# A change to a kernel

A Trainium2 kernel in raw Bass. Each change is traced through the code before it is run; then its result is given, and at the end why.

## The inputs

From the reference program:

~~~python
D_MODEL = 1024
BATCH = 1
SEQ = 256
DEPTH = 2
A_HEADS = 8
A_HEAD_DIM = 64
A_ROT_DIM = A_HEAD_DIM // 4
A_WIDTH = A_HEADS * A_HEAD_DIM
MOBA_BLOCK = 256
MOBA_TOPK = 3
MOBA_Q_CHUNK = 16
B_HEADS = 8
B_NOPE_DIM = 64
B_ROPE_DIM = 32
B_QK_DIM = B_NOPE_DIM + B_ROPE_DIM
B_V_DIM = 64
B_WIDTH = B_HEADS * B_V_DIM
B_Q_RANK = 384
B_KV_RANK = 256
ATTN_Q_BLOCK = 128
ROPE_THETA = 500000.0
N_BRANCH = 2
EPS = 1e-6
NEG = -1e30
D_FF = 2816
N_EXPERTS = 8
EXPERT_TOPK = 2
N_DENSE = (DEPTH + 1) // 2
N_MOE = DEPTH // 2
IN_SPLITS = (A_WIDTH, A_WIDTH, A_WIDTH, B_Q_RANK, B_KV_RANK, B_ROPE_DIM, N_BRANCH * D_MODEL)
IN_WIDTH = sum(IN_SPLITS)
SPLIT_IDX = tuple(int(v) for v in np.cumsum(IN_SPLITS)[:-1])
kernel_name = "hybrid_moba_mla_gated_moe_block"
_drawn_inputs = setup_inputs
def setup_inputs(seed: int = 0) -> dict:
    key = jax.random.key(seed)
    ks = jax.random.split(key, 24)
    f32 = jnp.float32
    def w(k, shape, fan_in):
        return jax.random.normal(k, shape, f32) * (fan_in ** -0.5)
    def g(k, shape):
        return 1.0 + 0.1 * jax.random.normal(k, shape, f32)
    return {
        "x": jax.random.normal(ks[0], (BATCH, SEQ, D_MODEL), f32),
        "attn_norm": g(ks[1], (DEPTH, D_MODEL)),
        "w_in": w(ks[2], (DEPTH, D_MODEL, IN_WIDTH), D_MODEL),
        "moba_q_norm": g(ks[3], (DEPTH, A_HEAD_DIM)),
        "moba_k_norm": g(ks[4], (DEPTH, A_HEAD_DIM)),
        "mla_cq_norm": g(ks[5], (DEPTH, B_Q_RANK)),
        "w_uq": w(ks[6], (DEPTH, B_Q_RANK, B_HEADS * B_QK_DIM), B_Q_RANK),
        "mla_ckv_norm": g(ks[7], (DEPTH, B_KV_RANK)),
        "w_ukv": w(ks[8], (DEPTH, B_KV_RANK, B_HEADS * (B_NOPE_DIM + B_V_DIM)), B_KV_RANK),
        "mla_q_norm": g(ks[9], (DEPTH, B_QK_DIM)),
        "mla_k_norm": g(ks[10], (DEPTH, B_QK_DIM)),
        "w_branch_a": w(ks[11], (DEPTH, A_WIDTH, D_MODEL), A_WIDTH),
        "w_branch_b": w(ks[12], (DEPTH, B_WIDTH, D_MODEL), B_WIDTH),
        "w_out": w(ks[13], (DEPTH, D_MODEL, D_MODEL), D_MODEL),
        "ffn_norm": g(ks[14], (DEPTH, D_MODEL)),
        "dense_w_gate_up": w(ks[15], (N_DENSE, D_MODEL, 2 * D_FF), D_MODEL),
        "dense_w_down": w(ks[16], (N_DENSE, D_FF, D_MODEL), D_FF),
        "router_w": w(ks[17], (N_MOE, D_MODEL, N_EXPERTS), D_MODEL),
        "expert_w_gate_up": w(ks[18], (N_MOE, N_EXPERTS, D_MODEL, 2 * D_FF), D_MODEL),
        "expert_w_down": w(ks[19], (N_MOE, N_EXPERTS, D_FF, D_MODEL), D_FF),
    }
def setup_inputs(seed=0):
    import zlib
    import numpy as np
    out = dict(_drawn_inputs(seed))
    spreads = {}
    factors = {}
    for name, (base, spread) in spreads.items():
        noise = np.random.default_rng([zlib.crc32(name.encode()), seed]).standard_normal(out[name].shape)
        drawn = base * np.exp(spread * noise) if base else spread * noise
        out[name] = __import__('jax').numpy.asarray(drawn.astype(out[name].dtype))
    for name, factor in factors.items():
        out[name] = (out[name] * factor).astype(out[name].dtype)
    return out
~~~

## The kernel

This version passes the check below. Parts that the changes do not touch are left out, as marked.

~~~python
import math
from contextlib import ExitStack
import numpy as np
import concourse.bass as bass
from concourse import mybir
F32 = mybir.dt.float32
F32R = mybir.dt.float32r
I32 = mybir.dt.int32
BF16 = mybir.dt.bfloat16
ALU = mybir.AluOpType
ACT = mybir.ActivationFunctionType
AX_X = mybir.AxisListType.X
P = 128
D = 1024
T = 256
NT = T // P
DT = D // P
# ... lines 18 to 28 left out
OFF_Q, OFF_K, OFF_V, OFF_LOW = 0, WIDTH, 2 * WIDTH, 3 * WIDTH
OFF_GATE = OFF_LOW + LOW
DFF = 2816
NEXP, TOPK = 8, 2
CAP = 128
PASSES = -(-T // CAP)
ITEMS = NEXP * PASSES
FF_W = (512, 512, 512, 512, 384, 384)
FF_AT = (0, 512, 1024, 1536, 2048, 2432)
# ... lines 38 to 63 left out
UNITS = mixer_units(0) + dense_units() + mixer_units(1)
U = {key[:3]: u for u, key in enumerate(UNITS)}
# ... lines 66 to 97 left out
def constants():
# ... lines 99 to 105 left out
    halves = lambda a: (np.asarray(a, np.float32).view(np.uint32) >> 16).astype(np.uint16).view(np.float32)
# ... lines 107 to 122 left out
        self.bank, self.fill, self.free, self.done = bank, fill, free, done
# ... lines 124 to 126 left out
    def use(self, bank, evacs=1, fills=1):
# ... lines 128 to 134 left out
def trunk(nc, a, out, h_rows):
# ... lines 136 to 151 left out
        for half in range(2):
# ... lines 153 to 181 left out
                tile["wo", l, t, half] = banks.use(t + 2 * half)
# ... lines 183 to 187 left out
        for half in range(2):
# ... lines 189 to 192 left out
            tile["xT", t, g] = banks.use(4 + 2 * t + g)
    tile["route"] = banks.use(0)
# ... lines 195 to 207 left out
    with ExitStack() as ctx:
        def sb(name, shape, dt=F32):
            return ctx.enter_context(nc.sbuf_tensor(name, shape, dt))
        def sem(name):
            return ctx.enter_context(nc.semaphore(name))
# ... lines 213 to 215 left out
        def over(name, shape, at, dt=F32R):
            return nc.alloc_sbuf_tensor_at(name, shape, dt, offset=at)
        ps = [ctx.enter_context(nc.psum_tensor(f"ps{b}", [P, 512], F32)) for b in range(8)]
# ... lines 219 to 226 left out
        MIX_COLS = 20224
        mix_at, mix = placed("mix", [P, MIX_COLS])
# ... lines 229 to 236 left out
        def con(name):
            return cst[:, CONST[name][0]:CONST[name][1]]
        ident = con("ident")
        ms_x, rs_x = small[:, 0:2], small[:, 2:4]
# ... lines 241 to 243 left out
        ss_h = small[:, 20:84].rearrange("p (w c) -> p w c", w=4)
# ... lines 245 to 271 left out
        merged = [over(f"merged_{n}", [P, DT, T], mix_at + 4 * (o_tb + DT * T * j)) for j, n in enumerate(("hi", "lo"))]
# ... lines 273 to 285 left out
        e_act = mix[:, o:o + 512]
# ... lines 287 to 289 left out
        o = part(NT * CAP)
        sel = mix[:, o:o + NT * CAP].rearrange("p (t c) -> p t c", t=NT)
        o = part(6 * (ITEMS + 2))
        route = mix[:, o:o + 6 * (ITEMS + 2)].rearrange("p (q i) -> p q i", q=6)
        o = part(12)
        stage = mix[:, o:o + 6]
        gate_next, gate_now = mix[:, o + 7:o + 8], mix[:, o + 8:o + 9]
        o = part(16 * 5)
# ... lines 298 to 303 stand in the diff
        last_item = over("last_item", [1, 1], ints, I32)
        rows_next, rows_now = (over(n, [CAP, 1], ints + 32 * (j + 1), I32)
                               for j, n in enumerate(("rows_next", "rows_now")))
        o_raw = 3840
        assert ints + 128 <= mix_at + 4 * (o_raw - D)
        g_row = mix[:, o_raw - D:o_raw]
        e_raw = raw + [mix[:, o_raw + UNIT * r:o_raw + UNIT * (r + 1)] for r in range(E_RAW - RAW)]
        assert o_raw + UNIT * (E_RAW - RAW) <= o_tb
        xT = over("xT", [P, DT, T], hT_at, F32)
# ... lines 313 to 318 left out
        filled = [sem(f"bank{b}_filled") for b in range(8)]
        drained = [sem(f"bank{b}_drained") for b in range(8)]
# ... lines 321 to 330 left out
        norm_rstd = sem("norm_rstd")
# ... lines 332 to 351 left out
        merged_ready = sem("merged_ready")
# ... lines 353 to 369 left out
        gath_lo = sem("gath_lo")
        g_row_in = sem("g_row_in")
        router_set = sem("router_set")
        h_gained = sem("h_gained")
        h_out = sem("h_out")
        x_out = sem("x_out")
# ... lines 376 to 380 left out
        rows_added = sem("rows_added")
        route_exp = sem("route_exp")
        sel_bits = sem("sel_bits")
# ... lines 384 to 389 stand in the diff
        def view(b, *shape):
            n = math.prod(shape)
            flat = ps[b][:, 0:n]
            return flat if len(shape) == 1 else flat.rearrange("p (a c) -> p a c", a=shape[0])
# ... lines 394 to 410 left out
        def _(sp):
            def rows(ap):
                return ap.rearrange("(k p) c -> p k c", p=P)
            def source(kind, x0, x1):
                if kind == "low":
                    return 2, LOW, a["w_in"][x0, x1 * 2 * P:(x1 + 1) * 2 * P, OFF_LOW:OFF_LOW + LOW]
                if kind in ("q", "k", "v"):
                    at = {"q": OFF_Q, "k": OFF_K, "v": OFF_V}[kind]
# ... lines 419 to 430 left out
                if kind == "gu":
                    at, w = FF_AT[x0] + (x1 // 2) * DFF, FF_W[x0]
# ... lines 433 to 443 left out
            def load_up(i, p, e, j, piece, first):
                w, at, half = FF_W[j], FF_AT[j] + (piece // 2) * DFF, piece % 2
# ... lines 446 to 493 left out
        def _(pe):
            def fill(t):
                pe.wait_ge(drained[t.bank], t.free)
            def start(t):
                if t.free:
                    fill(t)
            def evacuated(t):
                pe.wait_ge(drained[t.bank], t.done)
            def ready(u):
                pe.wait_ge(split, u + 1)
            def three(out_, left, u, cols, first, final):
                (l_hi, l_lo), q = left, u % SPLIT
                pe.matmul(out_, l_hi, w_hi[q][:, cols], start=first, stop=False, skip_group_check=True)
                pe.matmul(out_, l_hi, w_lo[q][:, cols], start=False, stop=False, skip_group_check=True)
                return pe.matmul(out_, l_lo, w_hi[q][:, cols], start=False, stop=final, skip_group_check=True)
# ... lines 509 to 513 left out
            def own(parts, k, t):
                return [part_[:, k, t * P:(t + 1) * P] for part_ in parts]
            def done_with(last, u):
                if used_tile[u] is None:
                    last.then_inc(used, 1)
            def turn_normed(n, t):
                pe.wait_ge(h_scaled, 2 * n + t + 1)
                for g in range(2):
                    t_ = tile["hT", n, t, g]
                    start(t_)
                    for m in range(4):
                        last = pe.transpose(ps[t_.bank][:, m * P:(m + 1) * P], h[:, t, (4 * g + m) * P:(4 * g + m + 1) * P], ident)
                    last.then_inc(filled[t_.bank], 1)
            def mixer(l):
# ... lines 528 to 602 left out
                def scores(k):
# ... lines 604 to 606 left out
                    q, key = q_k(k)
# ... lines 608 to 616 left out
                def gates(k):
# ... lines 618 to 622 left out
                    for kt in range(DT):
                        at = kt * 2 * P + (k % 2) * P
# ... lines 625 to 671 left out
                def branch(m, b):
# ... lines 673 to 681 left out
                    for kt in range(4):
                        at = kt * 4 * P + (m % 4) * P
# ... lines 684 to 687 left out
                    if b == 1:
                        last.then_inc(filled[t_.bank], 1)
                def kv_up(t):
                    u = U["ukv", l, 0]
                    for half in range(2):
                        t_ = tile["ukv", l, t, half]
                        start(t_)
                        for r in range(2):
                            at = r * D + half * 512
                            last = three(ps[t_.bank][:, :], own(lowT, 3 + r, t), u, slice(at, at + 512), r == 0, r == 1)
                        last.then_inc(filled[t_.bank], 1)
# ... lines 699 to 717 left out
                branch(3, 0)
                for m in range(4):
                    branch(m, 1)
# ... lines 721 to 752 stand in the diff
                    for m in range(4):
                        kt = 4 * half + m
                        last = pe.transpose(ps[t_.bank][:, m * P:(m + 1) * P], x[:, t, kt * P:(kt + 1) * P], ident)
                    last.then_inc(filled[t_.bank], 1)
            def dense():
                def gate_up(j, p, t):
                    u, w = U["gu", j, p], FF_W[j]
                    for kk in range(4):
                        kt = 4 * (p % 2) + kk
# ... lines 762 to 771 left out
                def down(j, p, t, half, b):
                    lo = pieces(j)[p][0]
                    at = (b - lo) * D + half * 512
# ... lines 775 to 811 left out
                for t in range(NT):
                    for p, (lo, hi) in enumerate(pieces(j)):
                        if t == 0:
                            ready(U["dn", j, p])
# ... lines 816 to 818 left out
                                if b == BLOCKS[j] - 1:
                                    last.then_inc(d_y, 1)
                        if t == 1 and p == 0:
# ... lines 822 to 839 stand in the diff
                bank = ps[t_.bank]
                n_ = tile["total"]
                start(n_)
# ... lines 843 to 845 left out
                pe.wait_ge(sel_bits, 1)
                pe.matmul(bank[:, 0:8], before, chosen[:, 0, :], start=True, stop=True, skip_group_check=True)
                pe.matmul(bank[:, 8:16], every, chosen[:, 0, :], start=True, stop=False, skip_group_check=True)
                pe.matmul(bank[:, 8:16], before, chosen[:, 1, :], start=False, stop=True, skip_group_check=True).then_inc(filled[t_.bank], 1)
                for t in range(NT):
                    cols = slice(8 * t, 8 * t + 8)
                    pe.matmul(total[:, cols], every, chosen[:, 0, :], start=False, stop=False, skip_group_check=True)
                    last = pe.matmul(total[:, cols], every, chosen[:, 1, :], start=False, stop=True, skip_group_check=True)
                last.then_inc(filled[n_.bank], 1)
            def three_e(out_, left, q, cols, first, final):
                l_hi, l_lo = left
                pe.matmul(out_, l_hi, w_hi[q][:, cols], start=first, stop=False, skip_group_check=True)
                pe.matmul(out_, l_hi, w_lo[q][:, cols], start=False, stop=False, skip_group_check=True)
                return pe.matmul(out_, l_lo, w_hi[q][:, cols], start=False, stop=final, skip_group_check=True)
            def gate_up_e(i, j, first):
                w = FF_W[j]
                if not (first and j == 0):
# ... lines 863 to 868 stand in the diff
                        kt = 4 * (piece % 2) + kk
                        last = three_e(ps[piece // 2][:, 0:w], [part_[:, kt, :] for part_ in eT], q,
                                       slice(kk * w, (kk + 1) * w), kt == 0, kt == DT - 1)
                    last.then_inc(e_used, 1)
            def down_e(i, j, first):
# ... lines 874 to 876 left out
                for piece, (lo, hi) in enumerate(pieces(j)):
                    p = dn_pos(j) + piece
                    pe.wait_ge(e_split, unit_no(i, p) + 1)
                    for b in range(lo, hi):
                        for half in range(2):
                            at = (b - lo) * D + half * 512
# ... lines 883 to 885 left out
            def down_last(i):
                pe.wait_ge(e_turned, i * FF)
                for piece, (lo, hi) in enumerate(pieces(FF - 1)):
                    p = dn_pos(FF - 1) + piece
                    pe.wait_ge(e_split, unit_no(i, p) + 1)
                    for b in range(lo, hi):
                        for half in range(2):
                            at = (b - lo) * D + half * 512
# ... lines 894 to 903 left out
            def places(no):
                pe.wait_ge(sel_ready, no)
                for t in range(NT):
                    last = pe.matmul(ps[3][:, 0:2], sel[:, t, :], stage[:, 2 + 2 * t:4 + 2 * t], start=t == 0, stop=t == NT - 1)
                last.then_inc(meta_done, 1)
            def turn_rows(arrived_):
                pe.wait_ge(rows_in, arrived_)
                for g in range(2):
                    for m in range(4):
                        last = pe.transpose(ps[6 + g][:, m * CAP:(m + 1) * CAP], x_rows[:, (4 * g + m) * P:(4 * g + m + 1) * P],
                                            ident)
# ... lines 915 to 932 stand in the diff
                    gate_up_e(i, j, first)
                    down_e(i, j - 1, first)
                    turn_e(i, j, first)
                    if j == 2:
                        places(i + 2)
                    if j == FF - 2:
                        turn_rows(i * 16 + 16)
            def finish_items(i):
                pe.wait_ge(e_turned, i * FF + FF)
                pe.wait_ge(e_split, i * PER_ITEM + PER_ITEM)
                for half in range(2):
                    for piece, (lo, hi) in enumerate(pieces(FF - 1)):
                        for b in range(lo, hi):
                            at = (b - lo) * D + half * 512
# ... lines 947 to 951 left out
            pe.transpose(ps[7][:, 0:2 * GL], gcol_rows, ident[0:2 * GL, 0:2 * GL]).then_inc(gcol_turned, 1)
            turn_normed(0, 0)
            mixer(0)
            dense()
            turn_normed(2, 0)
            mixer(1)
            routing()
# ... lines 959 to 965 stand in the diff
            with pe.Fori(1, NEXP) as i:
                item(i)
            with pe.If(last > NEXP - 1):
                with pe.Fori(NEXP, ITEMS) as i:
# ... lines 970 to 972 left out
        def _(act):
            def full(t_):
                act.wait_ge(filled[t_.bank], t_.fill)
# ... lines 976 to 980 left out
            def copy_out(dst, t_, src):
                act.copy(dst, src).then_inc(drained[t_.bank], 1)
# ... lines 983 to 987 left out
            def square(n, t):
                if n == 0:
                    act.wait_ge(x_in[t], 16)
                for half in range(2) if n else ():
                    t_ = tile["dense", t, half] if n == 2 else tile["wo", n // 2, t, half]
                    act.wait_ge(drained[t_.bank], t_.done)
                act.activation(h[:, t, :], x[:, t, :], ACT.Square, scale=1.0 / 32, accum_out=ms_x[:, t:t + 1]).then_inc(norm_sq, 1)
            def hT_high(n, t):
                for g in range(2):
                    t_ = tile["hT", n, t, g]
                    full(t_)
                    for m in range(4):
                        kt = 4 * g + m
                        act.mul(hT_hi[:, kt, t * P:(t + 1) * P], ps[t_.bank][:, m * P:(m + 1) * P],
                                gain(*NORM_GAIN[n], kt)).then_inc(hT_hi_set, 1)
# ... lines 1003 to 1011 left out
            def mixer(l):
# ... lines 1013 to 1051 left out
                for half in range(2):
                    for t in range(NT):
                        t_ = tile["uq", l, t, half]
                        full(t_)
                        at = (2 * t + half) * n
# ... lines 1057 to 1159 left out
            def turned_x(t):
                t_ = tile["xT", t, 0]
                full(t_)
                copy_out(xT[:, 0:4, t * P:(t + 1) * P], t_, view(t_.bank, 4, P))
# ... lines 1164 to 1175 left out
            at = 0
            for w, n in (("moba_q_norm", A_DIM), ("moba_k_norm", A_DIM), ("mla_q_norm", B_DIM), ("mla_k_norm", B_DIM)):
                act.dma_start(g_heads[:, :, at:at + n], a[w].partition_broadcast(P)).then_inc(heads_in, 16)
# ... lines 1179 to 1193 left out
            square(1, 1)
            hT_high(1, 1)
            dense()
            square(2, 0)
            hi(67)
            hT_high(2, 0)
            square(2, 1)
# ... lines 1201 to 1220 stand in the diff
                    act.wait_ge(gath_done, i * 2 + (g + 1))
                    act.copy(eT[0][:, 4 * g:4 * g + 4, :], view(6 + g, 4, CAP)).then_inc(gath_hi, 1)
            def silu_e(i, j, first):
# ... lines 1224 to 1226 left out
                act.activation(e_act[:, 0:FF_W[j]], ps[0][:, 0:FF_W[j]], ACT.Silu).then_inc(e_silu, 1)
            def turned_high_e(no, blocks):
                act.wait_ge(turn_done, no)
                act.copy(e_hidT[0][:, 0:blocks, :], view(2, blocks, CAP)).then_inc(e_turned_hi, 1)
# ... lines 1231 to 1235 left out
            def item(i, first=False):
# ... lines 1237 to 1239 left out
                for p in order:
# ... lines 1241 to 1244 left out
                    if p == 0:
                        if not first:
                            act.wait_ge(e_used, i * PER_ITEM - 4)
# ... lines 1248 to 1253 stand in the diff
                        turned_high_e(i * FF + (turns[p] + 1), BLOCKS[turns[p]])
            def finish_items(i):
                for piece in range(2):
                    r, q, m = (piece - 2) % E_RAW, split_of(piece, False), unit_size(4 + piece)
                    act.wait_ge(unit_in[r], i * (16 * PER_ITEM // E_RAW) + 16 * PER_ITEM // E_RAW)
                    act.wait_ge(e_used, i * PER_ITEM + (PER_ITEM + piece - 1 - SPLIT))
                    act.copy(w_hi[q][:, 0:m], e_raw[raw_of(piece, False)][:, 0:m]).then_inc(e_hi_ready, 1)
# ... lines 1261 to 1263 left out
            act.wait_ge(items_known, 1)
# ... lines 1265 to 1274 left out
        def _(dve):
            steps = [0]
            def step(ins):
                steps[0] += 1
                ins.then_inc(dve_step, 1)
                dve.wait_ge(dve_step, steps[0])
            def full(t_):
                dve.wait_ge(filled[t_.bank], t_.fill)
# ... lines 1283 to 1287 left out
            def normed(n, t):
                dve.wait_ge(norm_rstd, 2 * n + t + 1)
                dve.tensor_scalar(h[:, t, :], x[:, t, :], rs_x[:, t:t + 1], None, ALU.mult).then_inc(h_scaled, 1)
            def hT_low(n, t):
                for g in range(2):
                    t_ = tile["hT", n, t, g]
                    dve.wait_ge(hT_hi_set, 16 * n + 8 * t + 4 * g + 4)
                    for m in range(4):
                        kt = 4 * g + m
                        cols = slice(t * P, (t + 1) * P)
# ... lines 1298 to 1331 left out
            def mixer(l):
# ... lines 1333 to 1355 left out
                def softmax_max(k):
# ... lines 1357 to 1361 left out
                    ins = dve.scalar_tensor_tensor(out=sc[:, k % 2, :], in0=ps[t_.bank][:, 0:3 * P], scalar=scale,
# ... lines 1363 to 1396 left out
                def take_y(quad):
# ... lines 1398 to 1403 left out
                    dve.tensor_tensor(y[:, b, :, q * T:(q + 1) * T].rearrange("p t (h c) -> p t h c", c=A_DIM),
                                      ps[t_.bank][:, :].rearrange("p (t h c) -> p t h c", t=NT, c=A_DIM),
                                      inv.unsqueeze(3).broadcast_to([P, NT, 4, A_DIM]), ALU.mult).then_inc(drained[t_.bank], 1)
                def yT_low(b):
                    for j in range(2):
# ... lines 1409 to 1411 left out
                        dve.tensor_tensor(yT[1][:, ms, :], view(t_.bank, 2, T), yT[0][:, ms, :].bitcast(F32),
                                          ALU.subtract).then_inc(drained[t_.bank], 1)
# ... lines 1414 to 1429 left out
                def merged_low(m):
                    dve.wait_ge(merged_hi_set, DT * l + m + 1)
                    dve.tensor_tensor(merged[1][:, m, :], prod[:, m % 2, 0:T], merged[0][:, m, :].bitcast(F32),
                                      ALU.subtract).then_inc(merged_ready, 1)
                for m in range(DT):
# ... lines 1435 to 1437 left out
                    if m > 1:
                        dve.wait_ge(merged_ready, DT * l + m - 1)
                    pair = prod[:, m % 2, :].rearrange("p (b c) -> p b c", b=2)
                    gates = gate.rearrange("p (b m) c -> p m b c", b=2)[:, m, :, :]
                    ins = dve.tensor_tensor(pair, view(t_.bank, 2, T), gates, ALU.mult)
                    ins.then_inc(drained[t_.bank], 1)
                    dve.wait_ge(drained[t_.bank], t_.done)
                    dve.tensor_tensor(pair[:, 0, :], pair[:, 0, :], pair[:, 1, :], ALU.add).then_inc(merged_sum, 1)
                    if m:
                        merged_low(m - 1)
                    if m in (0, 2, 4, 5):
# ... lines 1449 to 1456 stand in the diff
                    else:
                        full(t_)
                    xs = x[:, t, half * 512:(half + 1) * 512]
                    dve.tensor_tensor(xs, xs, ps[t_.bank][:, :], ALU.add).then_inc(drained[t_.bank], 1)
            def dense():
                def hidden(j, t):
                    dve.wait_ge(d_silu, 2 * j + t + 1)
                    dve.wait_ge(*unit_use(U["gu", j, 3]))
                    w = FF_W[j]
                    dve.tensor_tensor(d_hid[:, t, 0:w], d_act[:, t, 0:w], ps[2 + t][:, 0:w], ALU.mult).then_inc(d_hid_done, 1)
                def turned_low(j):
                    for t in range(NT):
                        dve.wait_ge(d_turned_hi, 2 * j + t + 1)
                        cols = slice(t * P, (t + 1) * P)
# ... lines 1471 to 1483 left out
            def turned_x(t):
                t_ = tile["xT", t, 1]
                full(t_)
                dve.tensor_copy(xT[:, 4:8, t * P:(t + 1) * P], view(t_.bank, 4, P)).then_inc(drained[t_.bank], 1)
            def gained(t):
                dve.wait_ge(norm_rstd, 6 + t + 1)
                dve.scalar_tensor_tensor(out=h[:, t, :], in0=x[:, t, :], scalar=rs_x[:, t:t + 1], in1=g_row, op0=ALU.mult,
                                         op1=ALU.mult).then_inc(h_gained, 1)
# ... lines 1492 to 1495 left out
            def split_low_e(i, p, first=False):
                low_of_unit(unit_no(i, p) + 1, raw_of(p, first), split_of(p, first), unit_size(p))
# ... lines 1498 to 1512 left out
            dve.tensor_tensor(router[:, :, :], router[:, :, :], ffn.unsqueeze(2).broadcast_to([P, DT, NEXP]),
                              ALU.mult).then_inc(router_set, 1)
# ... lines 1515 to 1526 left out
            add_to_x(0, "dense")
            normed(2, 0)
            lo(67)
            add_to_x(1, "dense")
            hT_low(2, 0)
            normed(2, 1)
            lo(68)
# ... lines 1534 to 1547 stand in the diff
                dve.tensor_copy(route[:, 2 + 2 * t, 0:ITEMS + 1], con("token")[:, t:t + 1].broadcast_to([P, ITEMS + 1]))
# ... lines 1549 to 1578 stand in the diff
            n_ = tile["total"]
            full(n_)
            dve.tensor_tensor(others, others, view(n_.bank, NT, NEXP), ALU.mult)
            step(dve.reduce_max(r2[3][:, 0:1], ps[n_.bank][:, 0:8], AX_X))
# ... lines 1583 to 1601 stand in the diff
                dve.wait_ge(staged, n_staged)
            def places_now(added):
                if added is not None:
# ... lines 1605 to 1607 left out
            def places_next(no, moved=None):
                if moved is not None:
                    dve.wait_ge(meta_now, moved)
                dve.wait_ge(meta_done, no)
                dve.tensor_copy(rows_next[:, :], ps[3][:, 0:1])
                dve.tensor_copy(gate_next, ps[3][:, 1:2]).then_inc(meta_next, 1)
            def one_hot(column, n_staged):
                stage_item(stage, column, n_staged)
# ... lines 1616 to 1625 stand in the diff
                    cols = slice(4 * g, 4 * g + 4)
                    dve.tensor_tensor(eT[1][:, cols, :], view(6 + g, 4, CAP), eT[0][:, cols, :].bitcast(F32),
                                      ALU.subtract).then_inc(gath_lo, 1)
            def hidden_e(i, j, used):
# ... lines 1630 to 1632 left out
                dve.tensor_tensor(e_hid[:, 0:w], e_act[:, 0:w], ps[1][:, 0:w], ALU.mult).then_inc(hid_done, 1)
# ... lines 1634 to 1637 left out
            def item(i, first=False):
                for p in range(PER_ITEM):
                    if first and p in (4, 5):
                        continue
                    if not (first and p < SPLIT):
                        split_low_e(i, p, first)
                    if p == 0:
                        if not first:
                            hidden_e(i, -1, i * PER_ITEM - 4)
                            gathered(i)
                    if p == 3 and not first:
# ... lines 1649 to 1654 stand in the diff
                        hidden_e(i, p // 6 - 1, unit_no(i, p - 3) + 1)
                    if p == 12:
                        one_hot(i + 2, i + 2)
                    if p > 9 and p % 6 == 3:
                        turned_low_e(i * FF + p // 6, BLOCKS[p // 6 - 1])
                    if p == 20:
                        places_now(None if first else i * 16)
                        places_next(i + 2, i + 1)
            def finish_items(i):
                low_of_unit(i * PER_ITEM + (PER_ITEM - 1), raw_of(0, False), split_of(0, False), unit_size(4))
                hidden_e(i, FF - 1, unit_no(i, up_at(FF - 1) + 3) + 1)
# ... lines 1666 to 1672 stand in the diff
                item(i)
            with dve.If(last > NEXP - 1):
                with dve.Fori(NEXP, ITEMS) as i:
# ... lines 1676 to 1678 left out
        def _(pool):
            pool.memset(half_neg[:, :], -0.5).then_inc(half_set, 1)
            pool.wait_ge(half_set, 1)
            def rstd(dst, src, parts, ms_sem, n, done):
# ... lines 1683 to 1687 left out
                pool.tensor_tensor(dst[:, 0:w], dst[:, 0:w], half_neg[:, 0:w], ALU.pow).then_inc(done, 1)
            def norm_rs(n):
                for t in range(NT):
                    pool.wait_ge(norm_sq, 2 * n + t + 1)
                    pool.tensor_scalar(rs_x[:, t:t + 1], ms_x[:, t:t + 1], 1.0, EPS, ALU.mult, ALU.add).then_inc(norm_ms, 1)
                    pool.wait_ge(norm_ms, 2 * n + t + 1)
                    pool.tensor_tensor(rs_x[:, t:t + 1], rs_x[:, t:t + 1], half_neg[:, 0:1], ALU.pow).then_inc(norm_rstd, 1)
            norm_rs(0)
            for l in range(DEPTH):
# ... lines 1697 to 1699 left out
                for w in range(4):
                    if w == 2:
                        for t in range(NT):
                            t_ = tile["ckv", l, t]
                            pool.wait_ge(drained[t_.bank], t_.done)
# ... lines 1705 to 1743 left out
def build(nc, shapes):
    args = {n: nc.dram_tensor(f"in_{n}_dram", s, F32, kind="ExternalInput").ap() for n, s in shapes.items()}
    out = nc.dram_tensor("out_dram", (1, T, D), F32, kind="ExternalOutput").ap()
    h_rows = nc.dram_tensor("h_rows_dram", (T, D), F32, kind="Internal").ap()
# ... lines 1748 to 1757 left out
~~~

## The check

Each version is built for the chip and then run in the instruction-level simulator with its race detector on. The run must end, and the outputs must be finite and agree with the reference within bounds. A version can fail by a data race, a semaphore race, a deadlock, NaN or inf, wrong values, a read of memory that it has not written, or a refusal by the build. The simulator fills memory that was never written with NaN and refuses most reads of bytes that still belong to an earlier tile.

## Change 1, to the kernel above

~~~diff
--- before.py
+++ after.py
@@ -298,6 +298,8 @@
         r16 = [mix[:, o + 16 * j:o + 16 * j + 16].rearrange("p (t e) -> p t e", t=NT) for j in range(5)]
         o = part(2 * 128)
         r128 = [mix[:, o + 128 * j:o + 128 * j + 128].rearrange("p (t e j) -> p t e j", t=NT, e=NEXP) for j in range(2)]
+        first_hot = mix[:, o:o + NT * CAP].rearrange("p (t c) -> p t c", t=NT)
+        first_h = mix[:, 0:D]
         o = part(16)
         r2 = [mix[:, o + 2 * j:o + 2 * j + 2] for j in range(8)]
         ints = -(-(mix_at + 4 * top[0]) // 32) * 32
@@ -384,6 +386,8 @@
         route_ready = sem("route_ready")
         items_known = sem("items_known")
         first_sel = sem("first_sel")
+        first_rows = sem("first_rows")
+        first_staged = sem("first_staged")
         sel_ready = sem("sel_ready")
         staged = sem("staged")
         dve_step = sem("dve_step")
@@ -721,32 +725,39 @@
                 for b in range(2):
                     for m in range(4, DT):
                         branch(m, b)
-                for t in range(NT):
-                    for w in range(4):
-                        u = U["wo", l, w]
+                def project_out(t, w, halves):
+                    u = U["wo", l, w]
+                    if t == 0:
+                        ready(u)
+                    for kk in range(2):
+                        kt = 2 * w + kk
                         if t == 0:
-                            ready(u)
-                        for kk in range(2):
-                            kt = 2 * w + kk
-                            if t == 0:
-                                pe.wait_ge(merged_ready, DT * l + kt + 1)
-                            for half in range(2):
-                                t_ = tile["wo", l, t, half]
-                                if kt == 0:
-                                    start(t_)
-                                at = kk * D + half * 512
-                                last = three(ps[t_.bank][:, :], own(merged, kt, t), u, slice(at, at + 512), kt == 0, kt == DT - 1)
-                                if kt == DT - 1:
-                                    last.then_inc(filled[t_.bank], 1)
-                        if t == 1 and w < 3:
-                            done_with(last, u)
-                        if t == 1 and w == 1:
-                            if l == 0:
-                                turn_normed(1, 0)
-                            else:
-                                turn_x(0)
-            def turn_x(t):
-                for half in range(2):
+                            pe.wait_ge(merged_ready, DT * l + kt + 1)
+                        for half in halves:
+                            t_ = tile["wo", l, t, half]
+                            if kt == 0:
+                                start(t_)
+                            at = kk * D + half * 512
+                            last = three(ps[t_.bank][:, :], own(merged, kt, t), u, slice(at, at + 512), kt == 0, kt == DT - 1)
+                            if kt == DT - 1:
+                                last.then_inc(filled[t_.bank], 1)
+                    if t == 1 and w < 3 and 1 in halves:
+                        done_with(last, u)
+                for w in range(4):
+                    project_out(0, w, range(2))
+                for w in range(2):
+                    project_out(1, w, range(2))
+                if l == 0:
+                    turn_normed(1, 0)
+                    for w in range(2, 4):
+                        project_out(1, w, range(2))
+                else:
+                    turn_x(0, range(2))
+                    for half in range(2):
+                        for w in range(2, 4):
+                            project_out(1, w, (half,))
+            def turn_x(t, halves):
+                for half in halves:
                     evacuated(tile["wo", DEPTH - 1, t, half])
                     t_ = tile["xT", t, half]
                     start(t_)
@@ -822,18 +833,20 @@
                             done_with(last, U["dn", j, p])
             def routing():
                 r_ = tile["route"]
-                for t in range(NT):
-                    if t:
-                        turn_x(t)
-                    for half in range(2):
-                        evacuated(tile["xT", t, half])
-                    if t == 0:
-                        start(r_)
-                        pe.wait_ge(router_set, 1)
-                    for kt in range(DT):
+                def logits(t, half):
+                    evacuated(tile["xT", t, half])
+                    for kt in range(4 * half, 4 * half + 4):
                         last = pe.matmul(ps[r_.bank][:, t * NEXP:(t + 1) * NEXP], xT[:, kt, t * P:(t + 1) * P],
                                          router[:, kt, :], start=kt == 0, stop=kt == DT - 1)
-                last.then_inc(filled[r_.bank], 1)
+                    return last
+                pe.wait_ge(router_set, 1)
+                start(r_)
+                turn_x(1, (0,))
+                logits(0, 0)
+                turn_x(1, (1,))
+                logits(0, 1)
+                logits(1, 0)
+                logits(1, 1).then_inc(filled[r_.bank], 1)
                 t_ = tile["rank"]
                 start(t_)
                 chosen, before, every = chosen_b, con("earlier").bitcast(BF16), con("ones").bitcast(BF16)
@@ -863,6 +876,8 @@
                     pe.wait_ge(hid_done, i * FF + j)
                 for piece in range(4):
                     p = up_at(j) + piece
+                    if first and j == 0 and piece < 2:
+                        pe.wait_ge(gath_lo, piece + 1)
                     pe.wait_ge(e_split, unit_no(i, p) + 1)
                     q = split_of(p, first)
                     for kk in range(4):
@@ -915,18 +930,24 @@
                     last.then_inc(gath_done, 1)
             def gather_first():
                 pe.wait_ge(first_sel, 1)
-                pe.wait_ge(h_gained, NT)
+                for half in range(2):
+                    for t in range(NT):
+                        last = pe.matmul(ps[4 + half][:, :], first_hot[:, t, :], x[:, t, half * 512:(half + 1) * 512], start=t == 0,
+                                         stop=t == NT - 1)
+                    last.then_inc(first_rows, 1)
                 for g in range(2):
+                    pe.wait_ge(first_staged, g + 1)
                     for m in range(4):
-                        cols = slice((4 * g + m) * P, (4 * g + m + 1) * P)
-                        for t in range(NT):
-                            last = pe.matmul(ps[6 + g][:, m * CAP:(m + 1) * CAP], h[:, t, cols], sel[:, t, :], start=t == 0,
-                                             stop=t == NT - 1)
+                        last = pe.transpose(ps[6 + g][:, m * CAP:(m + 1) * CAP], first_h[:, (4 * g + m) * P:(4 * g + m + 1) * P],
+                                            ident)
                     last.then_inc(gath_done, 1)
             def item(i, first=False):
-                pe.wait_ge(gath_lo, i * 2 + 2)
+                if not first:
+                    pe.wait_ge(gath_lo, i * 2 + 2)
                 gate_up_e(i, 0, first)
-                if not first:
+                if first:
+                    places(1)
+                else:
                     down_last(i)
                 turn_e(i, 0, first)
                 for j in range(1, FF):
@@ -959,7 +980,6 @@
             for b in range(8):
                 pe.wait_ge(drained[b], bank_done[b])
             gather_first()
-            places(1)
             item(0, True)
             pe.wait_ge(items_known, 1)
             last = pe.value_load(last_item[0:1, 0:1], min_val=NEXP - 1, max_val=ITEMS - 1)
@@ -1201,20 +1221,20 @@
             hi(68)
             hT_high(2, 1)
             mixer(1)
+            def keep_rows(t):
+                act.wait_ge(h_gained, t + 1)
+                act.dma_start(h_rows[t * P:(t + 1) * P, :], h[:, t, :]).then_inc(h_out, 16)
             square(3, 0)
             copy_high_e(0, 0, True)
+            turned_x(0)
             copy_high_e(0, 1, True)
-            turned_x(0)
+            keep_rows(0)
             copy_high_e(0, 2, True)
+            square(3, 1)
             turned_x(1)
-            square(3, 1)
-            for t in range(NT):
-                act.wait_ge(h_gained, t + 1)
-                act.dma_start(h_rows[t * P:(t + 1) * P, :], h[:, t, :]).then_inc(h_out, 16)
-            act.dma_start(out[0].rearrange("(t p) c -> p t c", p=P), x[:, :, :]).then_inc(x_out, 16)
             act.wait_ge(route_ready, 1)
             act.activation(r16[4], r16[1], ACT.Exp).then_inc(route_exp, 1)
-            act.activation(e_act[:, 0:16], r16[1].rearrange("p t e -> p (t e)"), ACT.Silu)
+            act.activation(ss_h[:, 0, :], r16[1].rearrange("p t e -> p (t e)"), ACT.Silu)
             copy_high_e(0, 3, True)
             def gathered(i):
                 for g in range(2):
@@ -1248,6 +1268,9 @@
                         gathered(i)
                     if p == 3 and not first:
                         turned_high_e(i * FF, BLOCKS[-1])
+                    if p == 8 and first:
+                        keep_rows(1)
+                        act.dma_start(out[0].rearrange("(t p) c -> p t c", p=P), x[:, :, :]).then_inc(x_out, 16)
                     if p == 9 and not first:
                         results(i, [unit_no(i, 5) + 1] * 2)
                     if p in turns:
@@ -1449,8 +1472,8 @@
                         lo(u0 + {0: 24, 2: 25, 4: 26, 5: 27}[m])
                 merged_low(DT - 1)
                 lo(u0 + 28)
-            def add_to_x(t, *key):
-                for half in range(2):
+            def add_to_x(t, *key, halves=range(2)):
+                for half in halves:
                     t_ = tile[(*key, t, half)]
                     if key[0] == "dense":
                         dve.wait_ge(d_y, 2 * t + half + 1)
@@ -1534,14 +1557,14 @@
             hT_low(2, 1)
             mixer(1)
             add_to_x(0, "wo", 1)
-            split_low_e(0, 0, True)
-            split_low_e(0, 1, True)
-            turned_x(0)
             dve.wait_ge(g_row_in, 16)
             gained(0)
-            add_to_x(1, "wo", 1)
+            split_low_e(0, 0, True)
+            turned_x(0)
+            add_to_x(1, "wo", 1, halves=(0,))
+            split_low_e(0, 1, True)
+            add_to_x(1, "wo", 1, halves=(1,))
             turned_x(1)
-            gained(1)
             dve.memset(route[:, 0:2, ITEMS + 1:ITEMS + 2], -1.0)
             dve.memset(route[:, 2:6, ITEMS + 1:ITEMS + 2], 0.0)
             for t in range(NT):
@@ -1549,30 +1572,27 @@
             t_ = tile["route"]
             full(t_)
             lg, less, tmp16, chosen, ex = r16[0], r16[1], r16[2], r16[3], r16[4]
-            dve.tensor_tensor(lg, view(t_.bank, NT, NEXP), rs_x.unsqueeze(2).broadcast_to([P, NT, NEXP]),
-                              ALU.mult).then_inc(drained[t_.bank], 1)
-            dve.wait_ge(drained[t_.bank], t_.done)
+            raw_lg = view(t_.bank, NT, NEXP)
+            lower = con("lower8").rearrange("p (e j) -> p e j", e=NEXP).unsqueeze(1).broadcast_to([P, NT, NEXP, NEXP])
+            step(dve.tensor_copy(lg, raw_lg))
             other = lg.unsqueeze(2).broadcast_to([P, NT, NEXP, NEXP])
             own = lg.unsqueeze(3).broadcast_to([P, NT, NEXP, NEXP])
-            lower = con("lower8").rearrange("p (e j) -> p e j", e=NEXP).unsqueeze(1).broadcast_to([P, NT, NEXP, NEXP])
             dve.tensor_tensor(r128[0], other, own, ALU.is_gt)
             step(dve.tensor_tensor(r128[1], other, own, ALU.is_equal))
             step(dve.tensor_tensor(r128[1], r128[1], lower, ALU.mult))
             step(dve.tensor_tensor(r128[0], r128[0], r128[1], ALU.add))
             step(dve.reduce_sum(tmp16, r128[0], AX_X))
             dve.tensor_scalar(chosen_b, tmp16, TOPK - 0.5, None, ALU.is_lt).then_inc(sel_bits, 1)
-            dve.tensor_scalar(chosen, tmp16, TOPK - 0.5, None, ALU.is_lt)
+            step(dve.tensor_scalar(chosen, tmp16, TOPK - 0.5, None, ALU.is_lt))
+            dve.wait_ge(norm_rstd, 8)
+            dve.tensor_tensor(lg, raw_lg, rs_x.unsqueeze(2).broadcast_to([P, NT, NEXP]), ALU.mult).then_inc(drained[t_.bank], 1)
+            dve.wait_ge(drained[t_.bank], t_.done)
             step(dve.reduce_max(r2[0], lg, AX_X))
             dve.tensor_tensor(less, lg, r2[0].unsqueeze(2).broadcast_to([P, NT, NEXP]), ALU.subtract).then_inc(route_ready, 1)
-            dve.wait_ge(sel_bits, 1)
-            dve.wait_ge(route_exp, 1)
+            dve.wait_ge(route_ready, 1)
             sign, others = tmp16, lg
             dve.tensor_scalar(sign, chosen, 2.0, -1.0, ALU.mult, ALU.add)
-            dve.tensor_scalar(others, chosen, -1.0, 1.0, ALU.mult, ALU.add)
-            step(dve.tensor_tensor(ex, ex, chosen, ALU.mult))
-            step(dve.reduce_sum(r2[1], ex, AX_X))
-            step(dve.reciprocal(r2[2], r2[1]))
-            step(dve.tensor_tensor(ex, ex, r2[2].unsqueeze(2).broadcast_to([P, NT, NEXP]), ALU.mult))
+            step(dve.tensor_scalar(others, chosen, -1.0, 1.0, ALU.mult, ALU.add))
             t_ = tile["rank"]
             full(t_)
             dve.tensor_tensor(sign, sign, view(t_.bank, NT, NEXP), ALU.mult).then_inc(drained[t_.bank], 1)
@@ -1583,19 +1603,12 @@
             dve.sem_inc(drained[n_.bank], 1)
             step(dve.tensor_tensor(route[:, 0:2, 1:1 + NEXP], sign, others, ALU.add))
             for t in range(NT):
-                last = dve.tensor_scalar(sel[:, t, :], con("slot_no"), route[:, t, 1:2], None, ALU.is_equal)
+                last = dve.tensor_scalar(first_hot[:, t, :], con("slot_no"), route[:, t, 1:2], rs_x[:, t:t + 1], ALU.is_equal, ALU.mult)
             last.then_inc(first_sel, 1)
-            step(dve.tensor_scalar(r2[4][:, 0:1], r2[3][:, 0:1], float(CAP), float(ITEMS - NEXP), ALU.is_gt, ALU.mult))
-            step(dve.tensor_scalar(r2[5][:, 0:1], r2[4][:, 0:1], float(NEXP - 1), None, ALU.add))
-            dve.tensor_copy(last_item[0:1, 0:1], r2[5][0:1, 0:1]).then_inc(items_known, 1)
-            for k in range(PASSES):
-                at = 1 + k * NEXP
-                if k:
-                    dve.scalar_tensor_tensor(out=route[:, 0:2, at:at + NEXP], in0=sign, scalar=float(-k * CAP), in1=others,
-                                             op0=ALU.add, op1=ALU.add)
-                for t in range(NT):
-                    last = dve.tensor_copy(route[:, 3 + 2 * t, at:at + NEXP], ex[:, t, :])
-            step(last)
+            for half in range(2):
+                cols = slice(half * 512, (half + 1) * 512)
+                dve.wait_ge(first_rows, half + 1)
+                dve.tensor_tensor(first_h[:, cols], ps[4 + half][:, :], g_row[:, cols], ALU.mult).then_inc(first_staged, 1)
             slot_no = con("slot_no")
             def stage_item(staged_, column, n_staged):
                 dve.tensor_copy(staged_, route[:, :, bass.ds(column, 1)].rearrange("p q i -> p (q i)")).then_inc(staged, 1)
@@ -1616,10 +1629,6 @@
                 for t in range(NT):
                     last = dve.tensor_scalar(sel[:, t, :], slot_no, stage[:, t:t + 1], None, ALU.is_equal)
                 last.then_inc(sel_ready, 1)
-            stage_item(stage, 1, 1)
-            dve.sem_inc(sel_ready, 1)
-            split_low_e(0, 2, True)
-            split_low_e(0, 3, True)
             def gathered(i):
                 for g in range(2):
                     dve.wait_ge(gath_hi, i * 2 + (g + 1))
@@ -1649,6 +1658,8 @@
                         turned_low_e(i * FF, BLOCKS[-1])
                     if p == (8 if first else 6):
                         hidden_e(i, 0, unit_no(i, 3) + 1)
+                        if first:
+                            places_next(1)
                     if p == 9:
                         turned_low_e(i * FF + 1, BLOCKS[0])
                     if p > 9 and p % 6 == 0 and p < PER_ITEM:
@@ -1666,7 +1677,26 @@
                 low_of_unit(i * PER_ITEM + PER_ITEM, raw_of(1, False), split_of(1, False), unit_size(5))
                 turned_low_e(i * FF + FF, BLOCKS[-1])
             gathered(0)
-            places_next(1)
+            split_low_e(0, 2, True)
+            dve.wait_ge(route_exp, 1)
+            step(dve.tensor_tensor(ex, ex, chosen, ALU.mult))
+            step(dve.reduce_sum(r2[1], ex, AX_X))
+            step(dve.reciprocal(r2[2], r2[1]))
+            step(dve.tensor_tensor(ex, ex, r2[2].unsqueeze(2).broadcast_to([P, NT, NEXP]), ALU.mult))
+            step(dve.tensor_scalar(r2[4][:, 0:1], r2[3][:, 0:1], float(CAP), float(ITEMS - NEXP), ALU.is_gt, ALU.mult))
+            step(dve.tensor_scalar(r2[5][:, 0:1], r2[4][:, 0:1], float(NEXP - 1), None, ALU.add))
+            dve.tensor_copy(last_item[0:1, 0:1], r2[5][0:1, 0:1]).then_inc(items_known, 1)
+            for k in range(PASSES):
+                at = 1 + k * NEXP
+                if k:
+                    dve.scalar_tensor_tensor(out=route[:, 0:2, at:at + NEXP], in0=sign, scalar=float(-k * CAP), in1=others,
+                                             op0=ALU.add, op1=ALU.add)
+                for t in range(NT):
+                    last = dve.tensor_copy(route[:, 3 + 2 * t, at:at + NEXP], ex[:, t, :])
+            step(last)
+            one_hot(1, 1)
+            split_low_e(0, 3, True)
+            gained(1)
             item(0, True)
             last = dve.value_load(last_item[0:1, 0:1], min_val=NEXP - 1, max_val=ITEMS - 1)
             with dve.Fori(1, NEXP) as i:
~~~

### Trace

1. Hunks in order.
- New names: `first_hot` over the 256 columns of `r128`, and `first_h` = `mix[:, 0:1024]`.
- New semaphores: `first_rows`, `first_staged`.
- PE: `project_out` splits the layer 1 projection by half, and `turn_x` takes halves.
- PE: `routing` interleaves the logits of bank 0 with the transposes of banks 6 and 7.
- PE: `gate_up_e` waits on `gath_lo` per piece. `gather_first` goes through banks 4 and 5 and then transposes into 6 and 7. `places(1)` moves behind the first gate/up.
- ACT: reordered copies and squares, `keep_rows`, a dummy Silu into `ss_h`, and the output DMAs at p == 8.
- DVE: `gained`, splits and adds reordered. Ranking uses raw logits. The gate arithmetic, `one_hot(1, 1)`, `split_low_e(0, 3)` and `gained(1)` come after `gathered(0)`. `places_next(1)` moves to p == 8.

2. Projection. The wo tiles use bank `t + 2 * half`, so t=1 has banks 1 and 3. In layer 1 the order is w=0,1 (both halves), `turn_x(0)`, half 0 w=2,3, half 1 w=2,3. Each bank still sees kt 0..7 once, with start at 0 and final at 7. Does `used` lose or reorder an increment? `1 in halves` gives w=0, w=1, then w=2 in half 1: three increments in unit order. Unit 3's last read is still the end of half 1. Those counts hold.

3. Could the t=1 work wait in a ring? DVE: `add_to_x(0)`, `gained(0)` (needs ACT `square(3, 0)` and Pool), split 0, `turned_x(0)`, add half 0, split 1, add half 1, `turned_x(1)`. ACT: square, copy 0, `turned_x(0)`, copy 1, `keep_rows(0)`, copy 2, `square(3, 1)`, `turned_x(1)`. Split 1 needs ACT copy 1, which needs PE's `turn_x(0)`, which needs only `add_to_x(0)`. Copy 2 may need wo w=2, issued by PE without a wait on later DVE work. No ring appears. The SP issue point of the `g_row` load is not printed; its wait now precedes splits 0 and 1.

4. Logits. `turn_x(1, (0,))` waits for wo(1,1,0), then `logits(0, 0)` runs kt 0..3 with start at 0, `turn_x(1, (1,))` writes bank 7, and `logits(0, 1)` finishes kt 4..7. Then t=1 starts at kt 0. By the Trainium skill's PSUM page a start clears the bits of its own bank; does anything clear bank 0 while t=0 is half summed? Only bank 7 is written in between, and t=0 is complete before t=1 starts. Reads of `xT` follow `evacuated(tile["xT", t, half])`, one for ACT's half and one for DVE's. `filled` rises once, after `logits(1, 1)`.

5. Routing on DVE. `lg` is first a raw copy, stepped; a positive `rs_x` per token keeps the order. `chosen` is stepped, then `dve.wait_ge(norm_rstd, 8)` guards `rs_x`, formerly guarded by `gained(1)`. The multiply reads the bank again and only then increments `drained`, so PE cannot refill it between the two reads. The removed `sel_bits` wait: `chosen_b` precedes the stepped `chosen` on the FIFO and both only read `tmp16`. `others` overwrites `lg` after `route_ready`, so the subtraction has finished. ACT's Exp reads `r16[1]` and writes `r16[4]`; DVE touches `ex` only after `route_exp`.

6. Dummy Silu: `ss_h[:, 0, :]` is [P, 16], matching 16 inputs. Could Pool still read `ss_h`? ACT has waited for `route_ready`, behind `norm_rstd` 8, Pool's last norm and later than its mixer work. `e_act` is no longer touched before item 0.

7. `first_hot`: 2 * 128 = 256 columns, exactly the `r128` part. The last `r128` read is the stepped `reduce_sum`. Its inputs are `route[:, t, 1:2]` (stepped) and `rs_x`, both fp32 [P,1] scalars, which the Trainium skill requires to share a dtype. Result: one-hot times rstd.

8. `gather_first`. PE has waited for every bank's drain. Bank 4 gets t=0,1 with start and stop, `first_rows` 1; bank 5 then, `first_rows` 2. DVE reads bank 4 at 1 and bank 5 at 2. PE writes bank 5 while DVE reads bank 4, and writes bank 6 only after `first_staged` 1, while DVE may read bank 5: different banks. Before transposing g=1 PE has `first_staged` 2, so later `down_e` writes to 4 and 5 follow both reads. x rows times rstd times `g_row` equals the old `h`, and the transpose gives [feature, slot] as before. x is final: both t=1 halves were awaited in `turn_x`.

9. What shares `mix[:, 0:1024]`? The part starts are not printed. The assert puts all parts and ints below column 2816, and the Silu's move away from `e_act` fits `e_act` lying there. `e_act` and `e_hid` are next written from gate/up results, which PE issues after the transposes. Older mixer readers precede the drains. An overlap with `eT` would race, since ACT writes `eT` for g=0 while PE transposes g=1; no printed line shows one.

10. PE item 0. Piece 0 (kt 0..3) waits `gath_lo` 1, piece 1 waits 2. Piece 2 waits `e_split` 3, given after `gathered(0)`; piece 3 waits 4, given after `one_hot(1, 1)`. Those need ACT copies 2 and 3, both before ACT's `gathered(0)`; the first four units already had their splits free before item 0. `route_exp` also precedes. No wait of DVE here asks for piece 2 or 3.

11. `places(1)` waits `sel_ready` 1. The old direct `sem_inc(sel_ready, 1)` is gone; `one_hot(1, 1)` supplies one, and item 0's `one_hot(2, 2)` at p == 12 the second. `staged` counts 1, 2 likewise. `stage` holds tokens and gates after `step(last)`. `places_next(1)` at p == 8 waits `meta_done` 1, which PE gives before `turn_e`, needing nothing from DVE beyond that. Could `one_hot(2, 2)` overwrite `sel` and `stage` while PE reads them? The `meta_done` wait at p == 8 closes it. Bank 3 is rewritten at j == 2 behind `sel_ready` 2, after the two copies out of it. `places_now` comes at p == 20.

12. `h`: `gained(1)` runs before DVE's `item(0)`; ACT waits `h_gained` 2 at p == 8, so the store has its producer ahead. `gather_first` no longer reads `h`, so dropping its wait is sound. ACT's square of t=1 wrote `h[:, 1]` before `norm_rstd` 8. `h_out` still totals 32 and `x_out` 16; their waits are in unprinted lines, and item 0's ACT work before p == 8 asks for neither.

13. `last_item` is still written before `items_known`, and PE, ACT and DVE load it after item 0. `dve_step` stays in program order, outside loops.

14. No fault found. The riskiest new access is the DVE write and PE read of `first_h`, closed by `pe.wait_ge(first_staged, g + 1)` and by the order of gate/up behind the transposes. What remains open is its unseen overlap and the `g_row` load's issue point. The forecast is a pass.

Verdict before the run: it passes the check (chance of passing: 80 in 100).

### Result

The version passed the check.

## Why change 1 passed

A near version failed with a data race:

~~~text
RaceCondition: Single-core race (core 0)
WRITE(mix) without proper synchronization with prior op WRITE(mix) which is Activation instruction #442, but this WRITE is only synchronized with Activation instructions through #440.
Prior Instruction I-7574 : ACT Activation out=[dt.float32@mix_set:[[20224, 128], [1, 16]]] in=[dt.float32@mix_set+2440:[[20224, 128], [1, 16]], 0, 1, 0] func=ActivationFunctionType.Silu 
Current Instruction I-9272 : DVE TensorTensor wait:S[first_rows]>=1 out=[dt.float32@mix_set:[[20224, 128], [1, 512]]] in=[dt.float32@ps4_set:[[512, 128], [1, 512]], dt.float32@mix_set+2816:[[20224, 128], [1, 512]]] op=AluOpType.mult  update:S[first_staged]++1
~~~

From that version to this one:

~~~diff
--- before.py
+++ after.py
@@ -1235,5 +1235,5 @@
             act.wait_ge(route_ready, 1)
             act.activation(r16[4], r16[1], ACT.Exp).then_inc(route_exp, 1)
-            act.activation(e_act[:, 0:16], r16[1].rearrange("p t e -> p (t e)"), ACT.Silu)
+            act.activation(ss_h[:, 0, :], r16[1].rearrange("p t e -> p (t e)"), ACT.Silu)
             copy_high_e(0, 3, True)
             def gathered(i):
~~~

`first_h = mix[:, 0:D]` borrows columns 0 to 1023 of `mix`. The near version's message puts ACT's dummy Silu at `mix_set`, columns 0 to 15, and DVE's multiply into `first_h` at columns 0 to 511. The Silu's destination was `e_act[:, 0:16]`, so `e_act` begins at column 0.

That Silu increments nothing. DVE's multiply waits for `first_rows`, a PE count, and the message says it is synchronised with ACT only through #440, while the Silu is #442. Even a wait on `route_exp`, raised by the Exp ahead of the Silu, would not show that the Silu had finished. The rule comes from the message: two writes to the same bytes by different engines need an ordering chain that covers the earlier one.

The passing version sends the Silu to `ss_h[:, 0, :]`, which is in `small`, not `mix`. The next ACT writes to `e_act` are `silu_e`'s, from `ps[0]`. They follow gate/up matmuls that PE issues after the transposes reading `first_h`, and the skill's TensorE page says matmuls complete in program order. Each transpose group follows `pe.wait_ge(first_staged, g + 1)`, so DVE's write is ordered too. `g_row` at +2816 lies clear of `first_h`.

The trace in hindsight. The forecast was right. Steps 6 and 9 decided it: step 6 records that `e_act` is untouched before item 0, and step 9 infers from the Silu's move that `e_act` shares `first_h`'s columns, then orders the later `e_act` writes behind the transposes. The message confirms the address, column 0. Step 9's placement was a guess from left-out part starts, and step 3's issue point of the `g_row` load was unseen. The pass settles both doubts for the simulator: no overlap with `eT` raced and no ring formed. On a chip this was not run.

To carry over. When a new scratch view borrows the bytes of an existing buffer, list every earlier writer and reader of those bytes, including a dummy activation whose result nobody reads and which increments no semaphore, and find the wait or explicit drain that covers each.
